# A change to a kernel

A Trainium2 kernel in raw Bass. Each change is traced through the code before it is run; then its result is given, and at the end why.

## The inputs

From the reference program:

~~~python
D_MODEL = 2048
BATCH = 1
SEQ = 256
DEPTH = 1
MLA_HEADS = 8
MLA_Q_RANK = 512
MLA_KV_RANK = 256
MLA_NOPE_DIM = 128
MLA_ROPE_DIM = 64
MLA_V_DIM = 128
MLA_QK_DIM = MLA_NOPE_DIM + MLA_ROPE_DIM
MLA_Q_BLOCK = 128
MOBA_HEADS = 8
MOBA_HEAD_DIM = 128
MOBA_BLOCK = 256
MOBA_TOPK = 3
MOBA_Q_CHUNK = 32
MLA_WIDTH = MLA_HEADS * MLA_V_DIM
MOBA_WIDTH = MOBA_HEADS * MOBA_HEAD_DIM
MIX_WIDTH = MLA_WIDTH + MOBA_WIDTH
IN_SPLITS = (MLA_Q_RANK, MLA_KV_RANK, MLA_ROPE_DIM, MOBA_WIDTH, MOBA_WIDTH, MOBA_WIDTH)
IN_PROJ_DIM = sum(IN_SPLITS)
FFN_DIM = 5632
ROPE_THETA = 10000.0
NORM_EPS = 1e-6
NEG_INF = -1e30
kernel_name = "hymba_mla_moba_macaron_block"
_drawn_inputs = setup_inputs
def setup_inputs(seed: int = 0) -> dict:
    key = jax.random.key(seed)
    ks = jax.random.split(key, 24)
    def w(k, fan_in, fan_out):
        return jax.random.normal(k, (DEPTH, fan_in, fan_out), jnp.float32) * fan_in ** -0.5
    def g(k, n):
        return 1.0 + 0.02 * jax.random.normal(k, (DEPTH, n), jnp.float32)
    return {
        "x": jax.random.normal(ks[0], (BATCH, SEQ, D_MODEL), jnp.float32),
        "ffn1_pre_g": g(ks[1], D_MODEL),
        "ffn1_w_gate": w(ks[2], D_MODEL, FFN_DIM),
        "ffn1_w_up": w(ks[3], D_MODEL, FFN_DIM),
        "ffn1_w_down": w(ks[4], FFN_DIM, D_MODEL),
        "ffn1_post_g": g(ks[5], D_MODEL),
        "mix_pre_g": g(ks[6], D_MODEL),
        "w_in": w(ks[7], D_MODEL, IN_PROJ_DIM),
        "mla_q_norm_g": g(ks[8], MLA_Q_RANK),
        "mla_kv_norm_g": g(ks[9], MLA_KV_RANK),
        "mla_w_uq": w(ks[10], MLA_Q_RANK, MLA_HEADS * MLA_QK_DIM),
        "mla_w_ukv": w(ks[11], MLA_KV_RANK, MLA_HEADS * (MLA_NOPE_DIM + MLA_V_DIM)),
        "mla_out_g": g(ks[12], MLA_WIDTH),
        "moba_out_g": g(ks[13], MOBA_WIDTH),
        "w_out": w(ks[14], MIX_WIDTH, D_MODEL),
        "mix_post_g": g(ks[15], D_MODEL),
        "ffn2_pre_g": g(ks[16], D_MODEL),
        "ffn2_w_gate": w(ks[17], D_MODEL, FFN_DIM),
        "ffn2_w_up": w(ks[18], D_MODEL, FFN_DIM),
        "ffn2_w_down": w(ks[19], FFN_DIM, D_MODEL),
        "ffn2_post_g": g(ks[20], D_MODEL),
    }
def setup_inputs(seed=0):
    import zlib
    import numpy as np
    out = dict(_drawn_inputs(seed))
    spreads = {}
    factors = {'ffn1_pre_g': 3.056,
     'ffn1_post_g': 4.423,
     'mla_q_norm_g': 6.387,
     'mla_kv_norm_g': 4.056,
     'mla_out_g': 22.667,
     'moba_out_g': 21.73,
     'mix_post_g': 10.629,
     'ffn2_pre_g': 19.875,
     'ffn2_post_g': 35.069}
    for name, (base, spread) in spreads.items():
        noise = np.random.default_rng([zlib.crc32(name.encode()), seed]).standard_normal(out[name].shape)
        drawn = base * np.exp(spread * noise) if base else spread * noise
        out[name] = __import__('jax').numpy.asarray(drawn.astype(out[name].dtype))
    for name, factor in factors.items():
        out[name] = (out[name] * factor).astype(out[name].dtype)
    return out
~~~

## The kernel

This version passes the check below. Parts that the changes do not touch are left out, as marked.

~~~python
from collections import namedtuple
from contextlib import ExitStack
import numpy as np
import concourse.bass as bass
from concourse import mybir
P = 128
TILES = 2
TOKENS = P * TILES
D = 2048
DC = D // P
FFN = 5632
FB = 256
N_FB = FFN // FB
FC = FFN // P
HEADS = 8
HD = 128
ROPE = 64
Q_RANK, KV_RANK = 512, 256
QC, KVC = Q_RANK // P, KV_RANK // P
BANK = 512
RAW = 4
PIECE = 2048
WARM = 20
SCRATCH = 1024
# ... lines 25 to 31 stand in the diff
EPS = 1e-6
MASKED = -1e30
MOBA_SCALE = float(HD) ** -0.5
MLA_SCALE = float(HD + ROPE) ** -0.5
IN_BLOCKS, UQ_BLOCKS, UKV_BLOCKS, OUT_BLOCKS = 8, 4, 4, 4
LAT = KV_RANK + ROPE
UQ_WIDTH = 2 * (HD + ROPE)
GU1 = 0
DOWN1 = GU1 + 4 * N_FB
DP = 32
IN = DOWN1 + DP
UQ = IN + 4 * IN_BLOCKS
UKV = UQ + UQ_BLOCKS
OUT = UKV + UKV_BLOCKS
GU2 = OUT + 4 * OUT_BLOCKS
DOWN2 = GU2 + 4 * N_FB
PIECES = DOWN2 + DP
HALF = DP // 2
B_GU1 = 0
B_IN = B_GU1 + N_FB
B_UQ = B_IN + IN_BLOCKS
B_UKV = B_UQ + UQ_BLOCKS
B_OUT = B_UKV + UKV_BLOCKS
B_GU2 = B_OUT
T_GU1 = 0
T_CQ = T_GU1 + N_FB
T_CKV = T_CQ + 1
T_QK = T_CKV + 1
T_UQ = T_QK + 4
T_UKV = T_UQ + UQ_BLOCKS
# ... lines 62 to 76 left out
def fills_before(first):
    return first // RAW - (2 * UNITS + 1 + DP // RAW) * (first >= IN)
def piece(first, i=0, step=0):
    return Piece(first + step * i, first % RAW, fills_before(first) + (step // RAW) * i, first % 2)
Unit = namedtuple("Unit", "u even")
FIRST, SECOND, LAST, TAIL = (Unit(n, n % 2 == 0) for n in (1, 2, UNITS, UNITS + 1))
LOOPS = (UNITS - 3) // 2
def unit_at(i, k):
    return Unit(i * 2 + (k + 3), k == 1)
def unit_behind(v):
    return Unit(v.u + 1, not v.even)
def down_chunks(n):
    return 2 * D_CHUNKS + 2 * (n % HALF)
L_A, L_B, L_C, L_D = range(PLAIN)
PLAIN_ROW = {L_D: 0, L_A: 1, L_B: 2, L_C: 3}
O_P3, O_P1, O_P7, O_P6, O_P2, O_P5, O_P4 = range(5, 12)
B_0, B_1, B_2, B_3 = range(12, 16)
MADE = {L_A: -1, O_P6: 0, L_B: 1, L_C: 2, O_P2: 3, O_P5: 4, L_D: 5, O_P4: 6}
USED = {L_A: 0, O_P6: 1, L_B: 2, O_P2: 3, L_C: 4, O_P5: 5, O_P4: 6, L_D: 7}
MADE_FIRST = {B_0: 0, O_P6: 1, B_1: 2, B_2: 3, O_P2: 4, O_P5: 5, B_3: 6, O_P4: 7, L_D: 8}
USED_FIRST = {B_0: 0, O_P6: 1, B_1: 2, O_P2: 3, B_2: 4, O_P5: 5, B_3: 6, O_P4: 7, L_D: 8}
MADE_TAIL = {L_A: -1, L_B: 0, L_C: 1}
USED_TAIL = {L_A: 0, L_B: 1, L_C: 2}
OP_COUNT = {O_P3: 1, O_P1: 2, O_P7: 3}
OP_TURN = {O_P3: 1, O_P1: 0, O_P7: 1, O_P6: 0, O_P2: 1, O_P5: 0, O_P4: 1}
A11, A21, A12, A22 = range(4)
S1, S2, S3, S4 = range(4)
FAR_BANK, X_BANK = 0, 5
R11, R12, R21, R22 = range(4)
D_ORDER = (O_P1, O_P3, O_P2, O_P7, O_P5, O_P6, O_P4)
D_GROUPS = 4
D_STEPS = len(D_ORDER) * D_GROUPS
D_HALF = D_STEPS // 2
QUAD_LOADS = UNITS + D_GROUPS
SIDE_A11, SIDE_SUMS, SIDE_REST = range(3)
QUAD_AT = {R22: 0, R11: 1, R12: 2, R21: 3}
DOWN_QUAD_AT = {R12: 0, R21: 1, R11: 2, R22: 3}
OP_RAW = {O_P1: R11, O_P3: R22, O_P7: R22, O_P6: R11, O_P5: R12, O_P2: R21, O_P4: R11}
DOWN_RAW = {O_P1: R11, O_P3: R22, O_P7: R22, O_P6: R11, O_P5: R12, O_P2: R21, O_P4: R21}
def build_layer(nc, x, xT_in, stream, paired, gains, post_gains, rope, out):
    ctx = ExitStack()
    with ctx:
        def sb(name, shape, dt=F32, stack=ctx):
            return stack.enter_context(nc.sbuf_tensor(name, shape, dt))
        def sem(name):
            return ctx.enter_context(nc.semaphore(name))
        sb("align_pad", [P, ALIGN_PAD // 4])
        with ExitStack() as s:
            normed = sb("normed", [P, PAIRS, 4, P], F32, s)
# ... lines 126 to 137 stand in the diff
            act_hi = sb("act_hi", [P, DC, TOKENS], F32R, s)
            act_lo = sb("act_lo", [P, DC, TOKENS], F32R, s)
        with ExitStack() as s:
            side_hi = sb("side_hi", [P, D_CHUNKS, TOKENS], F32R, s)
            side_lo = sb("side_lo", [P, D_CHUNKS, TOKENS], F32R, s)
            sums_hi = sb("sums_hi", [P, 4, D_PAIRS, P], F32R, s)
            sums_lo = sb("sums_lo", [P, 4, D_PAIRS, P], F32R, s)
            sums_late = sb("sums_late", [P, 4, D_PAIRS, P], F32, s)
        q2T = sb("q2T", [P, HEADS, TOKENS])
        k2T = sb("k2T", [P, HEADS, TOKENS])
        q2pT = sb("q2pT", [P, HEADS // 2, TOKENS])
        sb("q2p_pad", [P, HEADS // 2, TOKENS])
        v2 = sb("v2", [P, TILES, HEADS * HD])
        with ExitStack() as s:
            hidT = sb("hidT", [P, FC, TOKENS], F32, s)
        with ExitStack() as s:
            sb("first_hid", [P, 4, TOKENS], F32, s)
            ahead = sb("ahead", [P, RAW, PIECE], F32, s)
            a11_hi = sb("a11_hi", [P, PAIRS, P], F32R, s)
            a11_lo = sb("a11_lo", [P, PAIRS, P], F32R, s)
            kept7 = sb("kept7", [P, BANK], F32, s)
        with ExitStack() as s:
            mix_hi = sb("mix_hi", [P, DC // 2, TOKENS], F32R, s)
            mix_lo = sb("mix_lo", [P, DC // 2, TOKENS], F32R, s)
        qkT = sb("qkT", [P, 2 * HEADS, TOKENS])
        v1 = sb("v1", [P, TILES, HEADS * HD])
        heads = sb("heads", [P, TILES, D])
        k2pT = sb("k2pT", [P, 2, TOKENS])
        tab_q = sb("tab_q", [P, TILES, MLA_TAB])
        sb("hid_pad", [P, 320])
        with ExitStack() as s:
            hid_split = sb("hid_split", [P, 2, 2, 2, TOKENS], F32R, s)
        with ExitStack() as s:
            op_hi1 = sb("op_hi1", [P, OPERAND], F32R, s)
            silu = sb("silu", [P, TILES, FB], F32, s)
        with ExitStack() as s:
            sb("junk_at", [P, 2, 2, 2, TOKENS], F32, s)
            junk = sb("junk", [P, D], BF16, s)
        lat_hi = sb("lat_hi", [P, QC + KVC, TOKENS], F32R)
        lat_lo = sb("lat_lo", [P, QC + KVC, TOKENS], F32R)
        with ExitStack() as s:
            xT = sb("xT", [P, DC, TOKENS], F32, s)
        with ExitStack() as s:
            pair_hi = sb("pair_hi", [P, PAIRS, 4, P], F32R, s)
            pair_lo = sb("pair_lo", [P, PAIRS, 4, P], F32R, s)
            op_hi0 = sb("op_hi0", [P, OPERAND], F32R, s)
        op_hi = (op_hi0, op_hi1)
        with ExitStack() as s:
            sums_early = sb("sums_early", [P, 4, D_PAIRS, P], F32, s)
        with ExitStack() as s:
            scaled = sb("scaled", [P, TILES, D], F32, s)
        with ExitStack() as s:
            lat = sb("lat", [P, TILES, Q_RANK + KV_RANK + ROPE], F32, s)
        masked = sb("masked", [P, 2, 3 * P])
        probsT = sb("probsT", [P, 2, 3 * P])
        sb("lat_pad", [P, 128])
        turn_in = sb("turn_in", [P, TILES, BANK])
        rot_a = sb("rot_a", [P, BANK])
        rot_b = sb("rot_b", [P, BANK])
        tab_r = sb("tab_r", [P, TILES, MOBA_TAB])
        gain_row = sb("gain_row", [P, D])
        tab = sb("tab", [P, TILES, MOBA_TAB + MLA_TAB])
        with ExitStack() as s:
            end_parts = sb("end_parts", [P, 2, BANK], F32, s)
        probs = sb("probs", [P, 2, 3 * P])
        sb("probs_pad", [P, 192])
        with ExitStack() as s:
            hid = sb("hid", [P, TILES, FB], F32, s)
        sb("end_pad", [P, 64])
        sumsq = sb("sumsq", [P, TILES, 4])
        var = sb("var", [P, 10, TILES])
        peak = sb("peak", [P, 2, TILES])
        shift = sb("shift", [P, 2, TILES])
        total = sb("total", [P, 2, TILES])
        rtotal = sb("rtotal", [P, 2, TILES])
        sb("hid_rest", [P, TILES * FB - 128])
        ident = sb("ident", [P, P])
        mask = sb("mask", [P, 2 * P])
        gain = sb("gain", [P, G_ROWS])
# ... lines 217 to 224 stand in the diff
        rows_landed = [sem(f"rows_landed{t}") for t in range(TILES)]
        gains_landed = sem("gains_landed")
        tab_landed = sem("tab_landed")
        rows_spilled = sem("rows_spilled")
        gain_row_landed = sem("gain_row_landed")
        raw_landed = [sem(f"raw_landed{s}") for s in range(RAW)]
        stored = sem("stored")
        zeroed = sem("zeroed")
        consts_made = sem("consts_made")
        mask_cleared = sem("mask_cleared")
        hi_ready = sem("hi_ready")
        lo_ready = sem("lo_ready")
        mix_hi_half = sem("mix_hi_half")
        mix_lo_half = sem("mix_lo_half")
        hid_hi_ready = sem("hid_hi_ready")
        piece_used = sem("piece_used")
        tile0_done = sem("tile0_done")
        rows_ready = sem("rows_ready")
        quad_turned = sem("quad_turned")
        act_hi_ready = sem("act_hi_ready")
        act_ready = sem("act_ready")
        squared = sem("squared")
        var_ready = sem("var_ready")
        rs_ready = sem("rs_ready")
        silu_ready = sem("silu_ready")
        taken = sem("taken")
        turned = sem("turned")
        kept = sem("kept")
        tab_scaled = sem("tab_scaled")
        rot_step = sem("rot_step")
# ... lines 255 to 267 left out
        sum4_landed = sem("sum4_landed")
# ... lines 269 to 271 left out
        ahead_landed = [sem(f"ahead_landed{n}") for n in range(RAW)]
# ... lines 273 to 316 left out
        def turn_at(turn, k, j):
            bank = ((0, 6, 4, 6) if turn == 2 else (6, 4, 6, 4))[k] + j // 2
            return banks[:, bank, (j % 2) * TOKENS:(j % 2 + 1) * TOKENS]
# ... lines 320 to 327 left out
        def down_quad(q):
            at = DOWN_QUAD_AT[q] * D_OPERAND
            return raw[:, :, :].rearrange("p s n -> p (s n)")[:, at:at + D_OPERAND]\
                .rearrange("p (a n) -> p a n", a=D_PAIRS)
        def op_split_at(k):
            return op_split[:, k, :].rearrange("p (a n) -> p a n", a=D_PAIRS)
# ... lines 334 to 337 left out
        def quad_row(stage, v, q):
            return v.u * 4 + (4 * (ffn(stage) * UNITS - 1) + q)
        def pair_act(op, a):
            if op == O_P1:
                return a11_hi[:, a, :], a11_lo[:, a, :]
            if op in (O_P2, O_P4):
                t = 0 if op == O_P2 else 1
                return act_hi[:, 2 * a + 1, tile_of(t)], act_lo[:, 2 * a + 1, tile_of(t)]
            n = {O_P5: S1, O_P6: S2, O_P7: S3, O_P3: S4}[op]
            return pair_hi[:, a, n, :], pair_lo[:, a, n, :]
        def near_bank(v):
            return 2 if v.even else 6
        def op_slot(v, op):
            return (OP_TURN[op] + v.even) % 2
        def op_bank(v, op):
            if op in (O_P3, O_P2):
                return near_bank(v)
            if op in (O_P7, O_P4):
                return near_bank(v) + 1
            return X_BANK
        def made(stage, v, k):
            if v is FIRST:
                return stage + 13 + MADE_FIRST[k]
            return v.u * 8 + (stage + 7 + (MADE_TAIL if v is TAIL else MADE)[k])
        def used(stage, v, k):
            if v is FIRST:
                return stage + 13 + USED_FIRST[k]
            return v.u * 8 + (stage + 6 + (USED_TAIL if v is TAIL else USED)[k])
        def plain_turn(k):
            return {L_D: 0, L_A: 1, L_B: 0, L_C: 1}[k]
# ... lines 368 to 374 stand in the diff
        def near_block(v):
            return v.u * 2 + 2
        def far_block(v):
            return v.u * 2 + 3
        def unit_before(v):
            return Unit(v.u - 1, not v.even)
        def ffn(stage):
            return 0 if stage == GU1 else 1
        def per_unit(stage, u, count, n):
            return u * count + (ffn(stage) * count * UNITS - count + n)
        def down(stage):
            return 0 if stage == DOWN1 else 1
        def down_piece_of(stage, n):
            return Piece(stage + n, (4, 3)[n % 2], plain_fills(GU1 if stage == DOWN1 else GU2, TAIL, L_C) + n // 2,
                         n % 2)
        def down_group(n):
            return n // len(D_ORDER)
        def down_step(stage, n):
            return D_STEPS * down(stage) + n + 1
        def down_sum(stage, group, k):
            return 4 * (D_GROUPS * down(stage) + group) + k
        def side(stage, group, k):
            return 3 * (D_GROUPS * down(stage) + group) + k + 1
        def quad_loads(stage, group):
            return 16 * (QUAD_LOADS * down(stage) + UNITS + 1 + group)
        def down_bank(n):
            half, op = n // D_HALF, D_ORDER[n % len(D_ORDER)]
            if op == O_P2:
                return down_banks(half, 0)
            if op == O_P3:
# ... lines 405 to 433 left out
        def _(sp):
            def raw_free(pc):
                if not (isinstance(pc.index, int) and pc.index < RAW):
                    sp.wait_ge(lo_ready, pc.index - RAW + 1)
            def load(pc, width=PIECE):
                raw_free(pc)
                sp.dma_start(raw[:, pc.slot, 0:width], stream[bass.ds(pc.index, 1), :, 0:width]
                             .rearrange("o p n -> (o p) n")).then_inc(raw_landed[pc.slot], 16)
            def load_from(first, end):
                with sp.Fori(0, (end - first) // RAW) as i:
                    for n in range(RAW):
                        load(piece(first + n, i, RAW))
            def load_plain(stage, v, k):
                owner = v if k == L_D else unit_before(v)
                row = owner.u * PLAIN + (stage + 4 * DENSE - PLAIN + PLAIN_ROW[k])
                sp.dma_start(plain_raw(k), stream[bass.ds(row, 1), :, 0:PLAIN_WIDTH]
                             .rearrange("o p (c n) -> (o p) c n", c=PLAIN_CHUNKS))\
# ... lines 451 to 457 left out
            def load_unit(stage, v):
                behind = unit_behind(v)
                sp.wait_ge(op_lo_ready, per_unit(stage, v.u, 3, OP_COUNT[O_P7]))
                load_quad(stage, behind, R22)
# ... lines 462 to 467 left out
                load_quad(stage, behind, R21)
                sp.wait_ge(lo_ready, made(stage, v, O_P5))
                load_quad(stage, behind, R12)
                if v is FIRST:
                    sp.wait_ge(lo_ready, made(stage, v, O_P4))
                    load_quad(stage, behind, R11)
# ... lines 474 to 477 left out
                else:
# ... lines 479 to 481 left out
                    load_quad(stage, behind, R11)
                sp.wait_ge(lo_ready, made(stage, behind, L_A))
                load_plain(stage, behind, L_C)
            def load_units(stage):
# ... lines 486 to 490 left out
                for n, q in enumerate((R22, R11, R12, R21)):
                    sp.wait_ge(lo_ready, stage + 9 + n)
                    load_quad(stage, FIRST, q)
                    if n < RAW - 1:
# ... lines 495 to 506 left out
                load_down_quad(down_stage, 0, R11)
                load_down_quad(down_stage, 0, R22)
# ... lines 509 to 511 left out
                load_down_quad(down_stage, 0, R12)
                load_down_quad(down_stage, 0, R21)
# ... lines 514 to 519 left out
            def load_down(stage, n):
                pc = down_piece_of(stage, n)
                sp.dma_start(raw[:, pc.slot, :], stream[pc.index, :, :]).then_inc(plain_landed[pc.split], 16)
            def load_down_quad(stage, group, q):
                row = 8 * UNITS + 4 * (D_GROUPS * down(stage) + group) + q
                sp.dma_start(down_quad(q), paired[row, :, 0:D_OPERAND].rearrange("p (a n) -> p a n", a=D_PAIRS))\
# ... lines 526 to 529 left out
            def load_down_stage(stage, gain_row_use):
# ... lines 531 to 535 left out
                for n in range(1, D_STEPS):
# ... lines 537 to 551 left out
                    if op == O_P7 and not last:
                        sp.wait_ge(down_sum_ready, down_sum(stage, group, 3))
                        load_down_quad(stage, group + 1, R22)
                    elif op == O_P5 and not last:
                        sp.wait_ge(down_lo_ready, down_step(stage, n))
                        load_down_quad(stage, group + 1, R12)
                    elif op == O_P6 and not last:
                        sp.wait_ge(down_sum_ready, down_sum(stage, group, 4))
                        sp.wait_ge(down_lo_ready, down_step(stage, n))
                        load_down_quad(stage, group + 1, R11)
                    elif op == O_P4 and not last:
                        sp.wait_ge(down_lo_ready, down_step(stage, n))
                        load_down_quad(stage, group + 1, R21)
            def load_mix_first():
                sp.wait_ge(down_lo_ready, D_STEPS)
                for n in range(RAW):
                    if n == RAW - 1:
                        sp.wait_ge(lo_ready, IN)
                    pc = piece(IN + n)
                    sp.dma_start(raw[:, pc.slot, :], stream[pc.index, :, :]).then_inc(raw_landed[pc.slot], 16)
# ... lines 572 to 577 left out
            sp.dma_start(raw[:, 0, 0:PIECE // 2], stream[0, :, 0:PIECE // 2]).then_inc(first_landed, 16)
            for n in range(RAW):
# ... lines 580 to 582 left out
                if n == 0:
                    sp.dma_start(raw[:, 0, PIECE // 2:], stream[0, :, PIECE // 2:]).then_inc(raw_landed[0], 16)
            load(piece(RAW))
            for t in range(TILES):
                sp.dma_start(rows[:, t, :], x_dram[:, t, :]).then_inc(rows_landed[t], 16)
            for n in range(RAW + 1, 3 * RAW):
# ... lines 589 to 601 left out
            load_from(OUT, GU2 + 3 * RAW)
# ... lines 603 to 610 left out
        def _(pool):
# ... lines 612 to 625 left out
            def inverse_rms(job, parts, width, factor, col=0):
                c = factor ** -2
                for n in range(parts):
                    for t in range(TILES):
# ... lines 630 to 632 left out
                        if n == 0:
                            step(nc.gpsimd.tensor_scalar(var[:, job, one], sumsq[:, one, col], c / width, c * EPS,
                                                         ALU.mult, ALU.add))
                        else:
                            step(nc.gpsimd.tensor_scalar(var[:, job, one], sumsq[:, one, n], c / width,
                                                         var[:, job, one], ALU.mult, ALU.add))
# ... lines 639 to 641 left out
            def add_quads(stage, v):
                pool.wait_ge(sum_ready, per_unit(stage, v.u, 2, 1))
                nc.gpsimd.dma_start(quad_raw(R12), paired[bass.ds(quad_row(stage, v, R11), 1), :, :]
                                    .rearrange("o p n -> (o p) n"), accum_op=ALU.add,
                                    max_dma_last_dim=2 * OPERAND).then_inc(sum1_landed, 16)
                pool.wait_ge(lo_ready, made(stage, v, O_P6))
                nc.gpsimd.dma_start(quad_raw(R11), paired[bass.ds(quad_row(stage, v, R21), 1), :, :]
                                    .rearrange("o p n -> (o p) n"), accum_op=ALU.add,
# ... lines 650 to 677 left out
        def _(act):
            def take_high(pc, width=PIECE):
# ... lines 680 to 682 left out
                nc.scalar.activation(w_hi[:, pc.split, 0:width], raw[:, pc.slot, 0:width], ACT.Copy)\
                  .then_inc(hi_ready, 1)
            def turn_high(turn, k, chunks=range(4)):
# ... lines 686 to 689 left out
                for j in chunks:
                    c = 4 * k + j
                    nc.scalar.activation(act_split(turn, c)[0], turned_chunk(turn, c), ACT.Copy,
                                         scale=gain[:, DC * turn + c:DC * turn + c + 1]).then_inc(act_hi_ready, 1)
# ... lines 694 to 700 left out
            def gate(stage, b, parity):
# ... lines 702 to 704 left out
                for t in range(TILES):
                    nc.scalar.activation(silu[:, t, :], result(parity, t)[:, 0:FB], ACT.Silu,
                                         scale=rs[:, job, t:t + 1]).then_inc(silu_ready, 1)
            def plain_high(stage, v, k):
# ... lines 709 to 723 left out
                nc.scalar.activation(cut(w_hi, turn, PLAIN_CHUNKS, BANK), plain_raw(k), ACT.Copy).then_inc(hi_ready, 1)
            def ahead_high(stage, n):
                act.wait_ge(ahead_landed[n], 16 * (ffn(stage) + 1))
                act.wait_ge(piece_used, stage + 4 * (DENSE - 1) + n - 1 if n < 2 else used(stage, FIRST, B_0 + n - 2))
                nc.scalar.activation(w_hi[:, n % 2, :], ahead[:, n, :], ACT.Copy).then_inc(hi_ready, 1)
            def operand_high(stage, v, op, before=None):
                if op in (O_P3, O_P1, O_P2):
                    q = OP_RAW[op]
                    act.wait_ge(pair_landed[q], v.u * 16 + 16 * ffn(stage) * QUAD_LOADS)
                if op == O_P3 and before is not None:
                    act.wait_ge(piece_used, used(stage, before, O_P5))
                elif op == O_P1 and before is not None:
                    act.wait_ge(piece_used, used(stage, before, O_P4))
                elif op == O_P7:
                    act.wait_ge(sum_ready, per_unit(stage, v.u, 2, 1))
                    act.wait_ge(op_used, per_unit(stage, v.u, 3, OP_COUNT[O_P3]))
                elif op == O_P6:
                    act.wait_ge(sum_ready, per_unit(stage, v.u, 2, 2))
                    act.wait_ge(op_used, per_unit(stage, v.u, 3, OP_COUNT[O_P1]))
                elif op == O_P2:
                    act.wait_ge(op_used, per_unit(stage, v.u, 3, OP_COUNT[O_P7]))
                elif op == O_P5:
                    act.wait_ge(sum1_landed, per_unit(stage, v.u, 16, 16))
                    act.wait_ge(piece_used, used(stage, v, O_P6))
                elif op == O_P4:
                    act.wait_ge(sum4_landed, per_unit(stage, v.u, 16, 16))
                    act.wait_ge(piece_used, used(stage, v, O_P2))
                nc.scalar.activation(op_hi[op_slot(v, op)][:, :], op_raw(op), ACT.Copy)\
                  .then_inc(hi_ready if op in MADE else op_hi_ready, 1)
            def keep_p3(stage, v):
                if v is FIRST:
                    act.wait_ge(inv_ready, 2 * ffn(stage) + 2)
# ... lines 756 to 762 stand in the diff
                act.wait_ge(op_used, per_unit(stage, v.u, 3, OP_COUNT[O_P1]))
                nc.scalar.activation(banks[:, near_bank(v), :], banks[:, X_BANK, :], ACT.Copy, scale=inv[:, 0, 0:1])\
                  .then_inc(part_kept, 1)
            def keep_p7(stage, v):
                act.wait_ge(op_used, per_unit(stage, v.u, 3, OP_COUNT[O_P7]))
                nc.scalar.activation(kept7[:, :], banks[:, near_bank(v) + 1, :], ACT.Copy, scale=inv[:, 0, 1:2])\
                  .then_inc(part_kept, 1)
            def gate_at(stage, b, bank, done):
                first, job = (B_GU1, R_PRE1) if stage == GU1 else (B_GU2, R_PRE2)
                act.wait_ge(taken, b * 2 + 2 * first)
                act.wait_ge(piece_used, done)
                for t in range(TILES):
                    nc.scalar.activation(silu[:, t, :], banks[:, bank + t, 0:FB], ACT.Silu,
                                         scale=rs[:, job, t:t + 1]).then_inc(silu_ready, 1)
            def gate_near(stage, v, at):
                gate_at(stage, near_block(v), near_bank(v), used(stage, at, L_A))
            def gate_far(stage, v, at):
                gate_at(stage, far_block(v), FAR_BANK, used(stage, at, L_C))
            def first_unit(stage):
                v = FIRST
                keep_p3(stage, v)
                operand_high(stage, v, O_P7)
                keep_hidden(stage, 2)
                begin_near(stage, v)
                operand_high(stage, v, O_P6)
                ahead_high(stage, 1)
                ahead_high(stage, 2)
                keep_p7(stage, v)
                operand_high(stage, v, O_P2)
# ... lines 792 to 826 left out
            def gate_up(stage, turn):
                if turn == 0:
                    for j in range(4):
# ... lines 830 to 833 left out
                        nc.scalar.activation(w_hi[:, 0, quarter(j)], raw[:, 0, quarter(j)], ACT.Copy)\
# ... lines 835 to 839 left out
                    for half in range(2):
                        cols = slice(half * PIECE // 2, (half + 1) * PIECE // 2)
                        nc.scalar.activation(w_hi[:, 1, cols], raw[:, 1, cols], ACT.Copy)\
# ... lines 843 to 889 left out
            def take_high_down(pc):
                act.wait_ge(plain_landed[pc.split], 16 * (pc.fills + 1))
                act.wait_ge(piece_used, pc.index - 1)
                nc.scalar.activation(w_hi[:, pc.split, :], raw[:, pc.slot, :], ACT.Copy).then_inc(hi_ready, 1)
# ... lines 894 to 897 left out
            def down_operand_high(gu_stage, stage, n):
# ... lines 899 to 907 left out
                nc.scalar.activation(op_split_at(0), down_raw(op), ACT.Copy).then_inc(down_hi_ready, 1)
# ... lines 909 to 933 left out
            def take_high_last(pc):
# ... lines 935 to 937 left out
                for j in range(2):
                    cols = slice(j * D // 2, (j + 1) * D // 2)
                    nc.scalar.activation(w_hi[:, pc.split, cols], raw[:, pc.slot, cols], ACT.Copy)                      .then_inc(last_hi_ready, 1)
# ... lines 941 to 989 left out
            def latent_high(first, chunks, bank, g):
                for c in range(chunks):
                    nc.scalar.activation(lat_hi[:, first + c, :],
                                         banks[:, bank + c // 2, (c % 2) * TOKENS:(c % 2 + 1) * TOKENS],
                                         ACT.Copy, scale=gain[:, g + c:g + c + 1]).then_inc(lat_hi_ready, 1)
# ... lines 995 to 1043 left out
            def take_high_half(pc, half, first_half=None):
                cols = slice(half * PIECE // 2, (half + 1) * PIECE // 2)
# ... lines 1046 to 1048 left out
                ins = nc.scalar.activation(w_hi[:, pc.split, cols], raw[:, pc.slot, cols], ACT.Copy)
# ... lines 1050 to 1072 left out
            def exponentials(u):
                a = u % 2
                scale = MOBA_SCALE if u < HEADS else MLA_SCALE
# ... lines 1076 to 1079 left out
                nc.scalar.activation(probs[:, a, 0:P], masked[:, a, 0:P], ACT.Exp, bias=shift[:, a, 0:1],
                                     scale=scale, accum_out=total[:, a, 0:1])
                nc.scalar.activation(probs[:, a, P:], masked[:, a, P:], ACT.Exp, bias=shift[:, a, 1:2],
                                     scale=scale, accum_out=total[:, a, 1:2]).then_inc(probs_ready, 1)
# ... lines 1084 to 1146 left out
        def _(dve):
            def take_low(pc, width=PIECE):
                dve.wait_ge(hi_ready, pc.index + 1)
                nc.vector.tensor_tensor(w_lo[:, pc.split, 0:width], raw[:, pc.slot, 0:width],
# ... lines 1151 to 1170 left out
            def plain_low(stage, v, k):
                turn = plain_turn(k)
                dve.wait_ge(hi_ready, made(stage, v, k))
                nc.vector.tensor_tensor(cut(w_lo, turn, PLAIN_CHUNKS, BANK), plain_raw(k),
                                        cut(w_hi, turn, PLAIN_CHUNKS, BANK), ALU.subtract).then_inc(lo_ready, 1)
            def ahead_low(stage, n):
                dve.wait_ge(hi_ready, made(stage, FIRST, B_0 + n))
                nc.vector.tensor_tensor(w_lo[:, n % 2, :], ahead[:, n, :], w_hi[:, n % 2, :], ALU.subtract)\
                  .then_inc(lo_ready, 1)
            def operand_low(stage, v, op):
                if op in MADE:
                    dve.wait_ge(hi_ready, made(stage, v, op))
                else:
                    dve.wait_ge(op_hi_ready, per_unit(stage, v.u, 3, OP_COUNT[op]))
                slot = op_slot(v, op)
                nc.vector.tensor_tensor(op_lo[:, slot, :], op_raw(op), op_hi[slot][:, :], ALU.subtract)\
                  .then_inc(lo_ready if op in MADE else op_lo_ready, 1)
            def sum3(stage, v):
                dve.wait_ge(pair_landed[R12], v.u * 16 + 16 * ffn(stage) * QUAD_LOADS)
                nc.vector.tensor_tensor(quad_raw(R22), quad_raw(R22), quad_raw(R12), ALU.add).then_inc(sum_ready, 1)
            def sum2(stage, v):
                dve.wait_ge(sum_ready, per_unit(stage, v.u, 2, 1))
                nc.vector.tensor_tensor(quad_raw(R11), quad_raw(R11), quad_raw(R22), ALU.add).then_inc(sum_ready, 1)
            def begin_bank(bank, t, negative, kept_part, op):
                nc.vector.scalar_tensor_tensor(
                    out=banks[:, bank, :], in0=banks[:, X_BANK, :], scalar=inv[:, negative, t:t + 1], in1=kept_part,
                    op0=ALU.mult, op1=op).then_inc(banks_added, 1)
            def begin_near(stage, v):
                dve.wait_ge(part_kept, per_unit(stage, v.u, 3, 3))
                dve.wait_ge(piece_used, used(stage, v, O_P6))
                begin_bank(near_bank(v) + 1, 1, 0, kept7[:, :], ALU.add)
            def begin_far(stage, v):
# ... lines 1203 to 1209 stand in the diff
                sum2(stage, v)
                operand_low(stage, v, O_P7)
                operand_low(stage, v, O_P6)
                ahead_low(stage, 1)
                ahead_low(stage, 2)
                operand_low(stage, v, O_P2)
                begin_near(stage, v)
                operand_low(stage, v, O_P5)
                ahead_low(stage, 3)
                operand_low(stage, v, O_P4)
                plain_low(stage, v, L_D)
                begin_far(stage, v)
                multiply_hidden(stage, DENSE - 1, 2)
                operand_low(stage, SECOND, O_P3)
                plain_low(stage, SECOND, L_A)
                operand_low(stage, SECOND, O_P1)
                sum3(stage, SECOND)
            def unit(stage, v, last=False):
                behind, before = unit_behind(v), FIRST if v is SECOND else unit_before(v)
                sum2(stage, v)
                operand_low(stage, v, O_P7)
                operand_low(stage, v, O_P6)
                plain_low(stage, v, L_B)
                multiply_hidden(stage, near_block(before), near_bank(before))
                plain_low(stage, v, L_C)
                operand_low(stage, v, O_P2)
                begin_near(stage, v)
                operand_low(stage, v, O_P5)
                plain_low(stage, v, L_D)
                operand_low(stage, v, O_P4)
                multiply_hidden(stage, far_block(before), FAR_BANK)
# ... lines 1241 to 1246 left out
            def spread_rs(stage):
                job = R_PRE1 if stage == GU1 else R_PRE2
                for t in range(TILES):
                    ins = nc.vector.tensor_scalar(rs_rows[:, t, :], ident[:, :], 0.0, rs[:, job, t:t + 1],
                                                  ALU.mult, ALU.add)
                ins.then_inc(rs_spread, 1)
                nc.vector.reciprocal(inv[:, 0, :], rs[:, job, :]).then_inc(inv_ready, 1)
                dve.wait_ge(inv_ready, 2 * ffn(stage) + 1)
                nc.vector.tensor_scalar(inv[:, 1, :], inv[:, 0, :], -1.0, None, ALU.mult).then_inc(inv_ready, 1)
            def join_split(stage):
                dve.wait_ge(act_ready, (0 if stage == GU1 else 3 * DC) + W_CHUNKS)
                nc.vector.tensor_tensor(normed[:, :, :, :].rearrange("p a o n -> p (a o n)"),
                                        act_hi[:, 0:W_CHUNKS, :].rearrange("p c n -> p (c n)"),
                                        act_lo[:, 0:W_CHUNKS, :].rearrange("p c n -> p (c n)"), ALU.add)\
                  .then_inc(norm_step, 1)
            def norm_pairs(stage):
                dve.wait_ge(rs_turned, ffn(stage) + 1)
                dve.wait_ge(norm_step, 5 * ffn(stage) + 1)
                for a in range(PAIRS):
                    both = normed[:, a, :, :].rearrange("p (k t) n -> p k (t n)", k=2)
                    row = banks[:, X_BANK, 0:TOKENS].unsqueeze(1).to_broadcast([P, 2, TOKENS])
                    ins = nc.vector.tensor_tensor(both, both, row, ALU.mult)
                ins.then_inc(norm_step, 1)
            def sum_pairs(stage):
# ... lines 1271 to 1283 left out
                nc.vector.tensor_tensor(sum_at(S4), at(A12), sum_at(S2), ALU.add).then_inc(norm_step, 1)
# ... lines 1285 to 1292 left out
            def add_residual(job, turn, scale_last, following=None):
                def add(k, t):
# ... lines 1295 to 1299 left out
                    nc.vector.scalar_tensor_tensor(
                        out=rows[:, t, quarter(k)], in0=scaled[:, t, quarter(k)], scalar=rs[:, job, t:t + 1],
                        in1=rows[:, t, quarter(k)], op0=ALU.mult, op1=ALU.add).then_inc(rows_ready, 1)
                for k in range(4):
                    for t in range(TILES):
                        add(k, t)
# ... lines 1306 to 1314 left out
            def take_low_last(pc):
# ... lines 1316 to 1318 left out
                for j in range(2):
                    cols = slice(j * D // 2, (j + 1) * D // 2)
                    dve.wait_ge(last_hi_ready, j + 1)
                    nc.vector.tensor_tensor(w_lo[:, pc.split, cols], raw[:, pc.slot, cols], w_hi[:, pc.split, cols],
                                            ALU.subtract).then_inc(last_lo_ready, 1)
            def finish():
                def add_part(t, n):
# ... lines 1326 to 1328 left out
                    nc.vector.tensor_scalar(var[:, R_POST2, t:t + 1], sumsq[:, t, 1 + n:2 + n], 4.0 / D,
                                            var[:, R_POST2, t:t + 1], ALU.mult, ALU.add).then_inc(last_var_ready, 1)
                    nc.vector.tensor_tensor(scaled[:, t, quarter(2 + n)], banks[:, down_banks(1, t) + n, :],
                                            gain_row[:, quarter(2 + n)], ALU.mult).then_inc(y_scaled, 1)
                def add(t, k):
                    nc.vector.scalar_tensor_tensor(
                        out=rows[:, t, quarter(k)], in0=scaled[:, t, quarter(k)], scalar=rs[:, R_POST2, t:t + 1],
                        in1=rows[:, t, quarter(k)], op0=ALU.mult, op1=ALU.add).then_inc(rows_ready, 1)
                dve.wait_ge(var_ready, VAR_STEPS)
                for t in range(TILES):
# ... lines 1339 to 1343 left out
                    for k in range(4):
                        add(t, k)
            def gate_up(stage):
# ... lines 1347 to 1380 left out
                multiply_hidden(stage, near_block(LAST), near_bank(LAST))
                plain_low(stage, TAIL, L_C)
            def take_low_down(pc):
                dve.wait_ge(hi_ready, pc.index + 1)
                nc.vector.tensor_tensor(w_lo[:, pc.split, :], raw[:, pc.slot, :], w_hi[:, pc.split, :],
# ... lines 1386 to 1399 left out
            def down_sum3(stage, group):
                dve.wait_ge(pair_landed[R12], quad_loads(stage, group))
                nc.vector.tensor_tensor(down_quad(R22), down_quad(R22), down_quad(R12), ALU.subtract)\
                  .then_inc(down_sum_ready, 1)
            def down_sum1():
                nc.vector.tensor_tensor(down_quad(R12), down_quad(R12), down_quad(R11), ALU.subtract)\
                  .then_inc(down_sum_ready, 1)
            def down_sum2(stage, group):
                dve.wait_ge(down_sum_ready, down_sum(stage, group, 1))
                nc.vector.tensor_tensor(down_quad(R11), down_quad(R11), down_quad(R22), ALU.add)\
                  .then_inc(down_sum_ready, 1)
            def down_sum4(stage, group):
                dve.wait_ge(down_sum_ready, down_sum(stage, group, 3))
                nc.vector.tensor_tensor(down_quad(R21), down_quad(R21), down_quad(R11), ALU.subtract)\
                  .then_inc(down_sum_ready, 1)
            def sum_sides(stage, group):
# ... lines 1416 to 1418 left out
                nc.vector.tensor_tensor(to[:, S1, :, :], hid_at[:, :, 0, 1, :], hid_at[:, :, 1, 1, :], ALU.add)\
# ... lines 1420 to 1435 left out
            def end_sum(stage, half, to, bank_of, other, step):
                dve.wait_ge(end_step, 4 * (2 * down(stage) + half) + step)
                n = D_HALF * half + D_ORDER.index(bank_of)
                nc.vector.tensor_tensor(end_part(to), banks[:, down_bank(n), :], end_part(other), ALU.add)\
                  .then_inc(end_step, 1)
            def end_add(bank, k):
                nc.vector.tensor_tensor(banks[:, bank, :], banks[:, bank, :], end_part(k), ALU.add).then_inc(end_added, 1)
# ... lines 1443 to 1471 left out
            def down_proj(gu_stage, stage, sums_before, gain_loads):
# ... lines 1473 to 1476 left out
                multiply_hidden(gu_stage, N_FB - 1, FAR_BANK)
# ... lines 1478 to 1544 left out
            def rotate_done(a, b, to, count):
                dve.wait_ge(rot_step, count)
                return nc.vector.tensor_tensor(to, a, b, ALU.add)
# ... lines 1548 to 1562 left out
            def latent_low(first, chunks, bank, g):
                for c in range(chunks):
                    if c % 2 == 0:
                        dve.wait_ge(lat_hi_ready, first + c + 2)
                    nc.vector.scalar_tensor_tensor(
                        out=lat_lo[:, first + c, :],
                        in0=banks[:, bank + c // 2, (c % 2) * TOKENS:(c % 2 + 1) * TOKENS],
# ... lines 1570 to 1576 left out
            def mix_in():
# ... lines 1578 to 1590 left out
                for t in range(TILES):
# ... lines 1592 to 1600 left out
                    nc.vector.tensor_tensor(again, a, b, ALU.add).then_inc(pe_rows, 1)
# ... lines 1602 to 1667 left out
            def mask_scores(u):
                a = u % 2
                scale = MOBA_SCALE if u < HEADS else MLA_SCALE
# ... lines 1671 to 1674 left out
                nc.vector.tensor_tensor_reduce(
                    out=masked[:, a, 0:P], in0=s[:, 0:P], in1=mask[:, P:], scale=1.0, scalar=3 * MASKED,
                    op0=ALU.add, op1=ALU.max, accum_out=peak[:, a, 0:1])
                nc.vector.tensor_tensor_reduce(
                    out=masked[:, a, P:], in0=s[:, P:3 * P], in1=mask[:, :], scale=1.0, scalar=3 * MASKED,
                    op0=ALU.add, op1=ALU.max, accum_out=peak[:, a, 1:2]).then_inc(peaked, 1)
                dve.wait_ge(peaked, u + 1)
                nc.vector.tensor_scalar(shift[:, a, :], peak[:, a, :], -scale, None, ALU.mult)\
# ... lines 1683 to 1697 left out
            def take_low_half(pc, half, first_half=None):
                cols = slice(half * PIECE // 2, (half + 1) * PIECE // 2)
# ... lines 1700 to 1703 left out
                ins = nc.vector.tensor_tensor(w_lo[:, pc.split, cols], raw[:, pc.slot, cols],
# ... lines 1705 to 1757 left out
            for j in range(4):
# ... lines 1759 to 1762 left out
                nc.vector.tensor_tensor(w_lo[:, 0, quarter(j)], raw[:, 0, quarter(j)], w_hi[:, 0, quarter(j)],
                                        ALU.subtract).then_inc(chunk_lo_ready if j < 3 else lo_ready, 1)
                turn_low(0, 0, (j,))
            for half in range(2):
                cols = slice(half * PIECE // 2, (half + 1) * PIECE // 2)
# ... lines 1768 to 1771 left out
                nc.vector.tensor_tensor(w_lo[:, 1, cols], raw[:, 1, cols], w_hi[:, 1, cols],
# ... lines 1773 to 1791 left out
        def _(pe):
# ... lines 1793 to 1852 left out
            def plain_product(stage, v, k, owner):
                turn = plain_turn(k)
                pe.wait_ge(lo_ready, made(stage, v, k))
                bank = FAR_BANK if k in (L_B, L_C) else near_bank(owner)
                chunk = W_CHUNKS if k in (L_D, L_B) else W_CHUNKS + PLAIN_CHUNKS
                rhs_hi, rhs_lo = cut(w_hi, turn, PLAIN_CHUNKS, BANK), cut(w_lo, turn, PLAIN_CHUNKS, BANK)
                for j in range(PLAIN_CHUNKS):
                    c = chunk + j
                    for t in range(TILES):
                        mm = three_passes(banks[:, bank + t, :], act_hi[:, c, tile_of(t)], act_lo[:, c, tile_of(t)],
                                          rhs_hi[:, j, :], rhs_lo[:, j, :], start=False,
                                          stop=k in (L_A, L_C) and j == PLAIN_CHUNKS - 1, chain=True)
# ... lines 1865 to 1876 left out
            def product(stage, v, op):
# ... lines 1878 to 1894 left out
                for a in range(PAIRS):
                    hi, lo = pair_act(op, a)
                    mm = three_passes(banks[:, bank, :], hi, lo, op_hi[slot][:, quarter(a)],
                                      op_lo[:, slot, quarter(a)], start=fresh and a == 0, stop=a == PAIRS - 1,
# ... lines 1899 to 1932 left out
            def turn_rs(stage):
                pe.wait_ge(rs_spread, ffn(stage) + 1)
                for t in range(TILES):
                    mm = nc.tensor.matmul(banks[:, X_BANK, tile_of(t)], rs_rows[:, t, :], ident[:, :],
                                          start=True, stop=True)
                mm.then_inc(rs_turned, 1)
            def turn_hidden(stage, b):
# ... lines 1940 to 1943 left out
                for c in range(2):
                    for t in range(TILES):
                        mm = nc.tensor.transpose(banks[:, 4, c * TOKENS + t * P:c * TOKENS + (t + 1) * P],
# ... lines 1947 to 1992 left out
            def down_product(gu_stage, stage, n):
# ... lines 1994 to 2002 left out
                for a in range(D_PAIRS):
# ... lines 2004 to 2049 left out
            def turn_latent(first, chunks, bank, col, count):
                pe.wait_ge(taken, count)
                for c in range(chunks):
                    for t in range(TILES):
                        mm = nc.tensor.transpose(banks[:, bank + c // 2, (c % 2) * TOKENS + t * P:
                                                       (c % 2) * TOKENS + (t + 1) * P],
# ... lines 2056 to 2064 left out
            def mix_in():
# ... lines 2066 to 2071 left out
                for i in range(4):
                    dense_piece(piece(IN + 8 + i), i, B_IN + 2, 0)
                    if i == 1:
                        turn_latent(QC, KVC, 6, Q_RANK, 2 * B_IN + 4)
                        pe.wait_ge(pe_rows, 2)
                        for v in range(2):
                            for t in range(TILES):
                                at = v * TOKENS + t * P
# ... lines 2080 to 2233 left out
def rope_tables():
    parts = []
    for dim in (HD, ROPE):
        inv = (np.float32(1.0) / (np.float32(10000.0) ** (np.arange(0, dim, 2, dtype=np.float32) / np.float32(dim))))
        ang = np.arange(TOKENS, dtype=np.float32)[:, None] * inv.astype(np.float32)[None, :]
        parts += [np.cos(ang), -np.sin(ang), np.sin(ang)]
    return np.concatenate(parts, axis=1).astype(np.float32)
def lay_out_weights(w):
    stream = np.zeros((PIECES, P, PIECE), np.float32)
# ... lines 2243 to 2250 left out
    for n, gu, dn in ((1, GU1, DOWN1), (2, GU2, DOWN2)):
# ... lines 2252 to 2258 left out
        for half in range(2):
# ... lines 2260 to 2262 left out
            for g in range(D_GROUPS // 2):
                row = 8 * UNITS + 4 * (D_GROUPS * (n - 1) + D_GROUPS // 2 * half + g)
                paired[row:row + 4, :, 0:D_OPERAND] = [side_by_side([w_down[D_CHUNKS * g + 2 * a + k, :, 2 * half + b]
                                                                     for a in range(D_PAIRS)])
                                                       for k in range(2) for b in range(2)]
        for u in range(1, UNITS + 1):
            near, far = blocks[DENSE + 2 * (u - 1)], blocks[DENSE + 2 * (u - 1) + 1]
            row, mid = gu + 4 * DENSE + PLAIN * (u - 1), W_CHUNKS + PLAIN_CHUNKS
            stream[row:row + PLAIN, :, 0:PLAIN_WIDTH] = [side_by_side(b[c:c + PLAIN_CHUNKS])
                                                         for b in (near, far) for c in (W_CHUNKS, mid)]
            row = 4 * ((n - 1) * UNITS + u - 1)
            paired[row:row + 4] = [side_by_side([b[2 * a + k] for a in range(PAIRS)])
# ... lines 2275 to 2285 left out
def kernel(**inputs):
# ... lines 2287 to 2293 left out
    arrays = {
        "x": x,
        "x_turned": np.ascontiguousarray(x[0].reshape(TOKENS, DC, P).transpose(2, 1, 0)),
# ... lines 2297 to 2304 left out
    args.append(nc.dram_tensor("out_rows", (1, TOKENS, D), F32, kind="ExternalOutput").ap())
# ... lines 2306 to 2308 left out
~~~

## The check

Each version is built for the chip and then run in the instruction-level simulator with its race detector on. The run must end, and the outputs must be finite and agree with the reference within bounds. A version can fail by a data race, a semaphore race, a deadlock, NaN or inf, wrong values, a read of memory that it has not written, or a refusal by the build. The simulator fills memory that was never written with NaN and refuses most reads of bytes that still belong to an earlier tile. The race detector takes semaphore waits and drains, with what follows from them, as order. Queue order serves between TensorE's matmuls and transposes, except in the row-tile case below; on another engine it does not order a compute instruction's write after an earlier compute instruction's read, whatever the distance. It also counts as data races, when nothing orders them, two engines on one PSUM bank and 32-partition quadrant, reads included; two matmuls from different row tiles of one tiling mode into one bank and quadrant; and two Pool instructions in which different Q7 cores both read or both write the same 16 partitions, the cores being counted from each operand's start partition. A wait on an engine's compute instruction covers its earlier compute instructions. Most reads of SBUF or PSUM bytes last written under another tensor's name are refused, padding included.

## Change 1, to the kernel above

~~~diff
--- before.py
+++ after.py
@@ -25,7 +25,7 @@
 ALIGN_PAD = 896
 DENSE = 4
 UNITS = (N_FB - DENSE) // 2
-PAIRS, D_PAIRS = 5, 3
+PAIRS, D_PAIRS = 4, 3
 W_CHUNKS, D_CHUNKS = 2 * PAIRS, 2 * D_PAIRS
 PLAIN_CHUNKS = (DC - W_CHUNKS) // 2
 OPERAND, D_OPERAND, PLAIN_WIDTH = PAIRS * BANK, D_PAIRS * BANK, PLAIN_CHUNKS * BANK
@@ -126,12 +126,13 @@
             normed_sum = sb("normed_sum", [P, PAIRS, 4, P], F32, s)
         with ExitStack() as s:
             op_lo = sb("op_lo", [P, 2, OPERAND], F32R, s)
+            kept3 = sb("kept3", [P, BANK], F32, s)
+            plain_late = sb("plain_late", [P, PLAIN_CHUNKS, BANK], F32, s)
+            sb("quads_pad", [P, BANK], F32, s)
             quads = sb("quads", [P, 4, OPERAND], F32, s)
         op_split = sb("op_split", [P, 2, D_OPERAND], F32R)
         rows = sb("rows", [P, TILES, D])
         raw = sb("raw", [P, RAW + 1, PIECE])
-        with ExitStack() as s:
-            w_tail = sb("w_tail", [P, 4, PIECE], F32, s)
         w_hi = sb("w_hi", [P, 2, PIECE], F32R)
         w_lo = sb("w_lo", [P, 2, PIECE], F32R)
         with ExitStack() as s:
@@ -217,8 +218,7 @@
         rs = sb("rs", [P, 10, TILES])
         minus_half = sb("minus_half", [P, TILES])
         inv = sb("inv", [P, 2, TILES])
-        kept3 = raw[:, RAW, PLAIN_WIDTH:]
-        rs_rows = raw[:, RAW, PLAIN_WIDTH:PLAIN_WIDTH + TOKENS].rearrange("p (t n) -> p t n", t=TILES)
+        rs_rows = raw[:, RAW, 0:TOKENS].rearrange("p (t n) -> p t n", t=TILES)
         junk_mix = probs[:, 0, 0:256].bitcast(BF16)
         banks = ctx.enter_context(nc.psum_tensor("banks", [P, 8, BANK], F32))
         xT_landed = [sem(f"xT_landed{k}") for k in range(4)]
@@ -368,7 +368,7 @@
         def plain_raw(k):
             if plain_turn(k) == 0:
                 return raw[:, RAW, 0:PLAIN_WIDTH].rearrange("p (c n) -> p c n", c=PLAIN_CHUNKS)
-            return w_tail[:, 0:PLAIN_CHUNKS, PLAIN_WIDTH:]
+            return plain_late[:, :, :]
         def plain_fills(stage, v, k):
             before = 0 if stage == GU1 else 2 * UNITS + DP // 2
             return v.u * 2 + (before + {L_D: -1, L_B: -2, L_A: -3, L_C: -2}[k])
@@ -756,7 +756,7 @@
                 else:
                     act.wait_ge(banks_added, per_unit(stage, v.u - 1, 3, 3))
                 act.wait_ge(op_used, per_unit(stage, v.u, 3, OP_COUNT[O_P3]))
-                nc.scalar.activation(kept3, banks[:, near_bank(v), :], ACT.Copy, scale=inv[:, 0, 0:1])\
+                nc.scalar.activation(kept3[:, :], banks[:, near_bank(v), :], ACT.Copy, scale=inv[:, 0, 0:1])\
                   .then_inc(part_kept, 1)
             def begin_near(stage, v):
                 act.wait_ge(part_kept, per_unit(stage, v.u, 3, 1))
@@ -1203,7 +1203,7 @@
                 blocks = B_GU1 if stage == GU1 else B_GU2
                 dve.wait_ge(taken, 2 * blocks + 2 * DENSE - 2 if v is FIRST else v.u * 4 + (2 * blocks + 4))
                 dve.wait_ge(piece_used, used(stage, v, O_P5))
-                begin_bank(FAR_BANK, 0, 1, kept3, ALU.add)
+                begin_bank(FAR_BANK, 0, 1, kept3[:, :], ALU.add)
                 begin_bank(FAR_BANK + 1, 1, 1, kept7[:, :], ALU.subtract)
             def first_unit(stage):
                 v = FIRST
~~~

### Trace

1. The diff in order.
 - `PAIRS` goes from 5 to 4: `W_CHUNKS` 10 to 8, `PLAIN_CHUNKS` 3 to 4, `OPERAND` 2560 to 2048, `PLAIN_WIDTH` 1536 to 2048. `D_PAIRS` stays 3 and `D_OPERAND` 1536.
 - `kept3`, `plain_late` and `quads_pad` join the stack of `op_lo` and `quads`.
 - `w_tail` goes.
 - `kept3` leaves `raw`; `rs_rows` moves to columns 0:256 of `raw` slot 4.
 - `plain_raw` for turn 1 (`L_A`, `L_C`) becomes `plain_late`.
 - `keep_p3` and `begin_far` index the new `kept3`.

2. Shapes. `cut(w_hi, turn, PLAIN_CHUNKS, BANK)` now takes 4*512 = 2048 columns, one whole `w_hi` slot. `plain_raw` is [P, 4, 512] in both turns; `stream` has `PIECE` = 2048 columns, so `0:PLAIN_WIDTH` fits. `join_split` maps 8*256 = 2048 elements onto 4*4*128 = 2048. `plain_product` reads chunks 8..11 and 12..15, which with the paired chunks 0..7 makes 16. `quarter(a)` runs to a = 3. Shapes agree.

3. Legality. `kept3` is a 512-column F32 SBUF tile written by ScalarE from PSUM and read by VectorE as `in1`, with `in0` in PSUM. The Trainium skill's PSUM page lets a Vector instruction take at most one tensor input from PSUM, and that holds. `plain_late` is filled by an SP DMA, read by ScalarE and VectorE. The bytes are written under the reader's own name.

4. Addresses relative to the end of `align_pad`. Each inner `ExitStack` frees its bytes, so the following tensors overlay them: `op_split` 0..12288, `rows` 12288..28672, `raw` 28672..69632 (slots of 8192).
 Before: `op_lo` 0..20480, `quads` 20480..61440.
 After: `op_lo` 0..16384, `kept3` 16384..18432, `plain_late` 18432..26624, `quads_pad` 26624..28672, `quads` 28672..61440.
 So `quads` now sits exactly on raw slots 0..3. The footprint does not grow.

5. Do first quad loads hit live dense pieces? The loop waits `lo_ready` at `stage + 9 + n`, so piece 8+n is split. Its slot is n. `QUAD_AT` gives R22, R11, R12, R21 positions 0, 1, 2, 3, in load order. Each quad covers one slot, freed by its own wait. This closes on `sp.wait_ge(lo_ready, stage + 9 + n)`.

6. `kept3` over `rows` bytes. `keep_p3` waits `op_used` for `O_P3`, so the PE has consumed `op_lo`, which also overlays `rows` (12288..16384). The spill therefore had to precede the VectorE write that PE used, and the chain carries to `kept3`. The previous `kept3` reader is `begin_far`; the next unit's `act.wait_ge(banks_added, per_unit(stage, v.u - 1, 3, 3))` covers it. Closed on those waits.

7. `plain_late` reuse: `load_plain(stage, behind, L_C)` follows `sp.wait_ge(lo_ready, made(stage, behind, L_A))`, and `plain_low` itself waited on `hi_ready`, so ScalarE has read too. Closed. The reload of `rows` is in lines left out.

8. Other overlays that shrink. `op_hi1` ends at 8192 and `silu` lies at 8192..10240, still clear of `hid_split` 0..8192. In the `hidT` region `a11_hi` is 36864..38912 (block 18), `a11_lo` 38912..40960 (block 19), `kept7` 40960..43008 (block 20). Each lies over blocks no earlier than before, `kept7` now wholly over block 20; `multiply_hidden(stage, near_block(LAST), near_bank(LAST))` comes in the tail, after `begin_far` of `LAST`. No trouble there.

9. `rs_rows` at slot 4, columns 0:256. Before, it sat at 1536:1792, outside `plain_raw` of turn 0. Now the `L_D` DMA for `FIRST` covers 0:2048, `rs_rows` included. Writer: VectorE in `spread_rs`; reader: PE in `turn_rs`, which posts `rs_turned`, awaited by `norm_pairs`. Does the first `L_D` load wait for that? Its call is in the left-out lines 486 to 490. Undecided by the print, and formerly no such wait was needed.

10. The down quads. `DOWN_QUAD_AT` is unchanged; each takes 1536*4 = 6144 bytes inside `raw`: R12 28672..34816, R21 34816..40960, R11 40960..47104, R22 47104..53248.
 Old main quads: R22 20480..30720, R11 30720..40960, R12 40960..51200, R21 51200..61440. So down R11 touched only main R12, down R22 touched R12 and R21, and down R12 and R21 touched main R22 and R11.
 New main quads: R22 28672..36864, R11 36864..45056, R12 45056..53248, R21 53248..61440.
 Now down R11 (40960..47104) touches main R11 for 4096 bytes and R12 for 2048.

11. When is main R11 last read in unit 9 (`LAST`)? `OP_RAW[O_P4]` is R11, and `MADE` puts `O_P5` at 4, `L_D` at 5, `O_P4` at 6. With `stage` = 0: `made` for `O_P5` is 72+7+4 = 83, for `O_P4` 85. Main R12 is last read by `O_P5`, main R21 earlier, as the source of `O_P2`.
 Before the `O_P4` split, the Pool DMA of `add_quads` also accumulates into `quad_raw(R11)`.

12. The SP order is `load_down_quad(down_stage, 0, R11)`, then R22, then left-out lines 509 to 511, then R12 and R21. Under the old layout the first two needed only `O_P5` done, and the last two needed `O_P4`; the gap between the pairs fits exactly that split. The wait before the first load is in the left-out lines, but no hunk alters it. If it is 83, the R11 DMA starts while ScalarE and VectorE may still read columns of main R11 for `O_P4`. Could the load already wait for 85? Then nothing would separate the two pairs as far as main-quad freedom goes, so that reading is the weaker one.

13. Consequence. A DMA write into 40960..45056 against `operand_high` and `operand_low` of `O_P4` for `LAST`, and the accumulation, has nothing ordering it when the wait is for `O_P5`. The detector reports it as a data race, ahead of any comparison of values. SP issuing the load later in program order orders nothing with other engines.

14. Weighing. Shapes, names, space and the slot alignment of `quads` close. Two of the new overlaps count here: `rs_rows` under the first `L_D` load, and down R11 over main R11, whose read moved behind the probable wait. The second is supported by the visible split of the loads. The first possible failure is a data race; the exact waits are unprinted, so some chance of passing remains.

Verdict before the run: it fails with a data race (chance of passing: 30 in 100).

### Result

The version failed with a data race.

~~~text
RaceCondition: Single-core race (core 0)
WRITE(raw) without proper synchronization with prior op WRITE(quads) that updates sum4_landed to 144, but this WRITE only waited on sum4_landed >= 128. Both are SDMA packets (numbered per (queue, engine) ring, over the whole run, in the order their producers registered them): prior is packets on SWDGE queue 0 (qPoolDynamic) engines 0,1,2,3,4,5,6,7,8,9,10,11,12,13,14,15 (#17 on engine 0); current is packets on HWDGE queue of SP (qSPDynamicHW) engines 0,1,2,3,4,5,6,7,8,9,10,11,12,13,14,15 (#93 on engine 0): different DMA queues, and nothing but a waited semaphore orders packets across queues. Re [cut]
Prior Instruction I-1019 :  PL DMACopy wait:S[lo_ready]>=79 out=[dt.float32@quads_set+2048:[[8192, 128], [1024, 2], [1, 1024]]] in=[dt.float32@in_paired_set+8912896:[[2048, 128], [1024, 2], [1, 1024]]] queue=qPoolDynamic mode=Copy oob_is_err=True cce_op=AluOpType.add single_packet=False ant_dge_precooked=False  update:S[sum4_landed]+=16
Current Instruction I-315 :  SP DMACopy wait:S[lo_ready]>=83 out=[dt.float32@raw_set+3072:[[10240, 128], [1, 1536]]] in=[dt.float32@in_paired_set+18874368:[[2048, 128], [1, 1536]]] queue=qSPDynamicHW mode=Copy oob_is_err=True cce_op=AluOpType.bypass single_packet=False ant_dge_precooked=True  update:S[pair_landed0]+=16
~~~

## Trying a fix

Step 11 found it. The SP write at `raw` +3072, `DOWN_QUAD_AT[R11]` * 1536, waits only for `lo_ready` 83 (`O_P5`); Pool's write at `quads` +2048 raises `sum4_landed` to 144, unit 9. Needed: `R11` off columns 2048:4096. Swapping positions with `R12` needs no new wait. The message is cut.

~~~diff
--- before.py
+++ after.py
@@ -111,5 +111,5 @@
 SIDE_A11, SIDE_SUMS, SIDE_REST = range(3)
 QUAD_AT = {R22: 0, R11: 1, R12: 2, R21: 3}
-DOWN_QUAD_AT = {R12: 0, R21: 1, R11: 2, R22: 3}
+DOWN_QUAD_AT = {R11: 0, R21: 1, R12: 2, R22: 3}
 OP_RAW = {O_P1: R11, O_P3: R22, O_P7: R22, O_P6: R11, O_P5: R12, O_P2: R21, O_P4: R11}
 DOWN_RAW = {O_P1: R11, O_P3: R22, O_P7: R22, O_P6: R11, O_P5: R12, O_P2: R21, O_P4: R21}
~~~

Down `R11` now covers raw columns 0:1536, over main `R22`, last read before `O_P5`; down `R22` covers 4608:6144, free at 83. Down `R12` and `R21` cover main `R11`, as they did in the passing version, so their likely wait for `O_P4` still serves. Space is unchanged. The risks are faults hidden so far: the reload of `rows` over `plain_late` while the tail's `L_C` is in use, and `rs_rows` under `L_D` in the second FFN. Chance of passing: 60 in 100.

The patched version passed the check.

The pass confirms that the permuted `DOWN_QUAD_AT` suits the waits; the patched version was not run on a chip. The patch cures the fault and adds no wait. It gives up no part of the change. The wait for `O_P4` before down `R12` and `R21` is a guess at left-out lines, marked likely. Neither feared later fault appeared.

## Why change 1 failed

The deciding rule is in the message: only a waited semaphore orders packets across queues. The Trainium skill's DMA page agrees, and warns of lost writes beside an accumulate, so a chip is exposed to wrong data (not run). In the passing kernel down `R11` lay wholly in main `R12`, whose accumulation `O_P5` awaits before its split, so the early wait protected it.

The trace in hindsight. Steps 10 to 13 decided it, and they hold. Step 12 inferred the wait from left-out lines; the message confirms it. Step 13 listed possible partners for the write; the message names the accumulation, and the conflict with the `O_P4` reads remains likely but unnamed. Step 9's open doubt about `rs_rows` under the first `L_D` load is settled for the checker: the patched version keeps that placement and passes. Step 6 leaned on a spill order not printed, and the same pass settles it there.

To carry over. When a size constant moves one of two overlaid buffers, recompute which old sub-range each new load covers, and check that load's wait against the last reads and writes of exactly that sub-range, those of an accumulating DMA included.
